# A change to a kernel

A Trainium2 kernel in raw Bass. Each change is traced through the code before it is run; then its result is given, and at the end why.

## The inputs

From the reference program:

~~~python
D_MODEL = 1024
BATCH = 1
SEQ = 1024
DEPTH = 1
DEC_BATCH = 8
DEC_SEQ = 8
PAST_LEN = 256
PAGE_SIZE = 128
N_META = 16
HEAD_DIM = 64
D_ATT = D_MODEL // 2
N_HEADS = D_ATT // HEAD_DIM
D_SSM = D_MODEL // 4
SSM_GROUP = 16
N_SSM_GROUPS = D_SSM // SSM_GROUP
SSM_STATE = 64
D_POOL = D_MODEL // 4
POOL_WINDOWS = (2, 4, 8, 16)
POOL_GROUP = D_POOL // len(POOL_WINDOWS)
POOL_BUF = max(POOL_WINDOWS) - 1
D_IN = 3 * D_ATT + N_HEADS + D_SSM + D_POOL
Q_BLOCK = 128
SCALE = HEAD_DIM ** -0.5
N_EXPERTS = 16
N_EXPERT_GROUPS = 4
EXPERTS_PER_GROUP = N_EXPERTS // N_EXPERT_GROUPS
TOP_K = 2
D_EXPERT = D_MODEL // 4
ALPHA = (2 * DEPTH) ** 0.25
BETA = (8 * DEPTH) ** -0.25
LN_EPS = 1e-5
NEG_INF = -1e30
DT_MIN = 1e-3
DT_MAX = 1e-1
kernel_name = 'hybrid_fox_s5_pool_moe_step'
~~~

## The kernel

This version passes the check below. Parts that the changes do not touch are left out, as marked.

~~~python
import math
from contextlib import ExitStack, contextmanager
import concourse.bass as bass
from concourse import mybir
F32 = mybir.dt.float32
I32 = mybir.dt.int32
ALU = mybir.AluOpType
ACT = mybir.ActivationFunctionType
AX = mybir.AxisListType.X
P = 128
D = 1024
KD = D // P
# ... lines 13 to 17 left out
NT = (TOK + P - 1) // P
# ... lines 19 to 34 left out
E, EG, DE = 16, 4, 256
# ... lines 36 to 38 left out
ALPHA = 2 ** 0.25
# ... lines 40 to 47 left out
        self.eng, self.sem, self.n = eng, sem, 0
# ... lines 49 to 52 left out
def bcast_rows(ap, n):
    return ap.rearrange("(a w) -> a w", a=1).to_broadcast([n, ap.shape[0]])
# ... lines 55 to 62 left out
def hybrid_step(nc, A, O):
    ctx = ExitStack()
    with ctx:
        def sb(name, shape, dt=F32):
            return ctx.enter_context(nc.sbuf_tensor(name, shape, dt))
        made = []
        def sem(name):
            made.append(nc.alloc_semaphore(name=name))
            return made[-1]
        @contextmanager
        def phase():
            made.clear()
            with ExitStack() as mem:
                with nc.Block() as block:
                    yield mem, block
            nc.clear_and_free_semaphores(list(made))
            nc.all_engine_barrier()
        duo = [ctx.enter_context(nc.psum_tensor(f"banks{2 * i}_{2 * i + 1}", [P, 1024], F32)) for i in range(4)]
        bank = [duo[i // 2][:, 512 * (i % 2):512 * (i % 2) + 512] for i in range(8)]
        score_slot = duo[0:2]
        ctx.enter_context(nc.allow_non_contiguous_dma(reason="small parameter vectors"))
# ... lines 84 to 88 left out
        gb = sb("gb", [P, 2, D])
# ... lines 90 to 145 left out
        with phase() as (mem, block):
            def tmp(name, shape):
                return mem.enter_context(nc.sbuf_tensor(name, shape, F32))
# ... lines 149 to 171 left out
            gbf = gb[:, :, :].rearrange("p a d -> p (a d)")
# ... lines 173 to 199 left out
            s_pc = sem("n_pool_chain")
# ... lines 201 to 204 left out
            s_mm = sem("m_chunk_projected")
# ... lines 206 to 249 left out
            s_gs = sem("r_gate_ready")
# ... lines 251 to 365 left out
            def _(pool):
                G = nc.gpsimd
                chain = Link(pool, s_pc)
# ... lines 369 to 402 left out
            def _(pe):
# ... lines 404 to 414 left out
                def project(c, u):
# ... lines 416 to 428 left out
                    last.then_inc(s_mm, 1)
                def first_tile(t):
# ... lines 431 to 433 left out
                    for u in range(2):
# ... lines 435 to 437 left out
                        if t == 2:
                            last.then_inc(s_mm, 1)
# ... lines 440 to 602 left out
                for m in range(2):
                    for c0, cn in CHUNKS_T:
                        if n >= 2:
                            pe.wait_ge(s_gs, n - 1)
# ... lines 607 to 612 left out
            def _(act):
# ... lines 614 to 630 left out
                def take(c, u):
                    n = unit_no[c, u]
                    act.wait_ge(s_mm, n + 1)
# ... lines 634 to 736 left out
                for m in range(2):
                    for c0, cn in CHUNKS_T:
# ... lines 739 to 741 left out
                        S.activation(gate[n % 2][:, 0:cn], bank[4 + n % 2][:, 0:cn], ACT.Sigmoid,
                                     bias=bg[:, m:m + 1]).then_inc(s_gs, 1)
                        n += 1
            @block.vector
            def _(dve):
# ... lines 747 to 749 left out
                def stats(t):
# ... lines 751 to 753 left out
                    V.bn_stats(st[s][:, 0:6], xin[s][:, 0:512])
                    link(V.bn_stats(st[s][:, 6:12], xin[s][:, 512:1024]))
# ... lines 756 to 814 left out
                def input_matrix():
                    for k in ("bre", "bim"):
                        dve.wait_ge(s_ld[k], 16)
                    def over_c(x, *shape):
                        return x.unsqueeze(2).to_broadcast([P, NPAIR, 16])
# ... lines 820 to 822 left out
                def block_matrices():
                    dve.wait_ge(s_pm0, 4)
                    for (powers, nk, base, dst, sign_im) in ((wback, L, Bbar, Wbd, 1), (pw, L + 1, Craw, CA, -1)):
                        pr = [t[:, 0:NPAIR * nk * 16].rearrange("p (q k c) -> p q k c", q=NPAIR, k=nk) for t in prod]
                        def power(r):
                            x = powers[:, r, :, :].rearrange("p k q -> p q k")
                            return x.unsqueeze(3).to_broadcast([P, NPAIR, nk, 16])
                        def per_c(r):
                            return base[:, r, :, :].unsqueeze(2).to_broadcast([P, NPAIR, nk, 16])
# ... lines 832 to 843 left out
                def turns():
# ... lines 845 to 848 left out
                    while n < CHP:
# ... lines 850 to 852 left out
                        cr = en[:, cur, :].unsqueeze(2).to_broadcast([P, NPAIR, m])
                        ci = en[:, cur + 1, :].unsqueeze(2).to_broadcast([P, NPAIR, m])
# ... lines 855 to 869 left out
                def gate_sums_():
# ... lines 871 to 875 left out
                    V.tensor_tensor_scan(cum[:, 0:NPR], ones_col[0:H, :].to_broadcast([H, NPR]), lf[:, 0:NPR],
# ... lines 877 to 886 left out
                def dt_rows():
                    dve.wait_ge(s_ld["ldt"], 16)
                    chain(V.tensor_copy(ldtx.rearrange("q (g p) -> q g p", g=2),
                                        ldt[:, :].unsqueeze(2).to_broadcast([NPAIR, 2, SSMN])))
# ... lines 891 to 964 left out
                def scan_states(q0):
# ... lines 966 to 968 left out
                    for r in range(2):
                        for q in range(q0, q0 + 4):
                            last = V.tensor_tensor_scan(XS[:, r, q, 1:CHP + 1],
                                                        par[:, MAG4, q:q + 1].to_broadcast([P, CHP]),
# ... lines 973 to 981 left out
                A4 = [pw[:, r, L, :].unsqueeze(2).to_broadcast([P, NPAIR, BS]) for r in range(2)]
# ... lines 983 to 1017 left out
                def gates(n):
                    m, (c0, cn) = n // 3, CHUNKS_T[n % 3]
                    dve.wait_ge(s_gs, n + 1)
# ... lines 1021 to 1055 left out
        h_all = xT[:, :, :].rearrange("p k t -> p (k t)").rearrange("p (t d) -> p t d", d=D)
# ... lines 1057 to 1063 left out
        w_r = sb("w_r", [P, KD, E])
        gcol = sb("gcol", [P, 2, KD])
# ... lines 1066 to 1071 left out
        with phase() as (mem, block):
            def tmp(name, shape):
                return mem.enter_context(nc.sbuf_tensor(name, shape, F32))
# ... lines 1075 to 1103 left out
            gflat = gb[:, :, :].rearrange("p a d -> p (a d)")
# ... lines 1105 to 1233 left out
            def _(sp):
                kp = O["k_prompt"][0, 0].rearrange("t h d -> t (h d)")
                ks = O["k_sample"].rearrange("b l t h d -> (b l t) (h d)")
                def rows(i):
                    if i >= 2:
                        sp.wait_ge(s_free, bank_of[i - 2, NT - 1, 1] + 1)
                    sp.dma_start(nb[i % 2], gate_sums[1:2, 2 * i:2 * i + 2, 0:NPR].to_broadcast([P, 2, NPR])
# ... lines 1241 to 1256 left out
                sp.dma_start(w_r[:, :, :], A["w_router"].rearrange("(k p) n -> p k n", p=P)).then_inc(s_pr, 16)
                sp.dma_start(gcol[:, 0, :], A["ln1_g"][0].rearrange("(k p) -> p k", p=P)).then_inc(s_pr, 16)
                sp.dma_start(gcol[:, 1, :], A["ln1_b"][0].rearrange("(k p) -> p k", p=P)).then_inc(s_pr, 16)
# ... lines 1260 to 1295 left out
                for t in range(NT):
                    sp.dma_start(h_all[:, t, :], x_park[t]).then_inc(s_xl, 16)
# ... lines 1298 to 1305 left out
            def _(pe):
# ... lines 1307 to 1375 left out
                def inverses(i, grp):
# ... lines 1377 to 1379 left out
                    for t in range(t0, t1):
                        q = nq(t)
                        for h in range(2):
                            last = T.matmul(b[HD * h:HD * h + HD, (t - t0) * P:(t - t0) * P + q],
                                            rl[0:q, 2 * t + h:2 * t + h + 1].to_broadcast([q, HD]),
# ... lines 1385 to 1603 left out
        with phase() as (mem, block):
# ... lines 1605 to 1640 left out
            assert at >= 2 * KD * DE and at + NOV * E + P <= NT * DA
            cursor = [o]
            def small(*shape):
                n = math.prod(shape)
                ap = arena[:, cursor[0]:cursor[0] + n]
                cursor[0] += n
                if len(shape) == 1:
                    return ap
                return ap.rearrange("p (a b) -> p a b", b=shape[1])
            NG4 = E // EG
            BATCH = ((0, 4), (4, 6), (6, 8), (8, 9))
            all1 = small(P)
            aff, biased, both = (small(NT, E) for _ in range(3))
            masked = biased
            sel = small(NT * 2, E).rearrange("p (t c) e -> p t c e", c=2)
            scr = small(NT * 2, E).rearrange("p (t c) e -> p t c e", c=2)
            rank, past = biased, scr[:, :, 0, :]
            prior = small(NT + 1, E)
            pairs = small(NT * NG4, 6)
            gscore, key4 = small(NT, NG4), small(NT, NG4)
            best = small(NT * NG4)
            wsum = small(NT)
            pref4, pref16, cap16, end16, e16, nth = small(NG4), small(E), small(E), small(E), small(E), small(NOV)
            tokrow, away = small(NT, 2), small(NT, 2)
            cnt, nov, upto_ = small(E), small(E), small(E)
# ... lines 1666 to 1671 stand in the diff
            DW = KD * DE
            w_gu = [vflat[:, 0:2 * DW], arena[:, 0:2 * DW]]
            w_dn = [arena[:, 2 * DW + DW * n:2 * DW + DW * (n + 1)] for n in range(5)]
            at = 7 * DW
            xg = [arena[:, at + D * n:at + D * (n + 1)] for n in range(2)]
            xr = arena[:, at + 2 * D:at + 3 * D]
            ys = [arena[:, at + D * (3 + n):at + D * (4 + n)] for n in range(2)]
            yr = arena[:, at + 5 * D:at + 6 * D]
            sil = [arena[:, at + 6 * D + 2 * CAP * n:at + 6 * D + 2 * CAP * (n + 1)] for n in range(2)]
            assert at + 6 * D + 4 * CAP <= AR
            mall = mixT[:, :, :].rearrange("p k t -> p (k t)")
            xall = mall[:, 0:5 * KD * CAP].rearrange("p (s k n) -> p s k n", s=5, k=KD)
            at = 5 * KD * CAP
            hid = [mall[:, at + 2 * CAP * n:at + 2 * CAP * (n + 1)].rearrange("p (j n) -> p j n", j=2) for n in range(6)]
            gate_src = A["w_gate"][0].rearrange("e (p k) f -> e p (k f)", p=P)
            up_src = A["w_up"][0].rearrange("e (p k) f -> e p (k f)", p=P)
            down_src = A["w_down"][0].rearrange("e (j p) d -> e p j d", p=P)
            SLOTS = 8
            ya = [arena[:, D * s:D * (s + 1)] for s in range(SLOTS)]
            yb = [arena[:, D * (SLOTS + s):D * (SLOTS + s + 1)] for s in range(SLOTS)]
            dg = [[vflat[:, P * (2 * t + c):P * (2 * t + c + 1)] for c in range(2)] for t in range(NT)]
            st2 = [mem.enter_context(nc.sbuf_tensor(f"ln2_st{s}", [P, 20], F32)) for s in range(SLOTS)]
            def turn_no(e):
                return e + e // 4 + 1
            def out_no(e):
                return e + e // 4
            B_HT, B_LG, B_SC, B_K, B_PT, B_OUT = 2, 4, 5, (6, 7), 6, 7
            LO, RK, TOT = 128, 192, 320
            s_k = [sem(f"d_keys_loaded{i}") for i in range(2)]
            s_vl = sem("d_values_loaded")
            s_zero = sem("d_cleared")
            s_cst = sem("d_constants")
            s_kt = sem("d_keys_turned")
            s_kc = sem("d_keys_copied")
            s_q = sem("d_new_keys_placed")
            s_sc = sem("d_scores")
            s_mx = sem("d_maxima")
            s_ex = sem("d_exponentials")
            s_rc = sem("d_inverse_sums")
            s_tt = sem("d_turned")
            s_tc = sem("d_turned_copied")
            s_pv = sem("d_weighted")
            s_wo = sem("d_weighted_scaled")
# ... lines 1715 to 1720 stand in the diff
            s_lr = sem("c_logits_shifted")
            s_wob = sem("c_out_weights_high")
            s_gb = [sem(f"c_gain_shift{n}") for n in range(2)]
            s_mm = sem("c_projected")
            s_res = sem("c_residual_added")
            s_v = sem("c_vector_chain")
            s_var = sem("c_variance")
            s_std = sem("c_std")
            s_nb = sem("c_bias")
            s_cen = sem("c_centred")
            s_gn = sem("c_gained")
            s_h = sem("c_h_ready")
            s_ht = sem("c_h_turned")
            s_hc = sem("c_hT_copied")
            s_lg = sem("c_logits")
            s_lc = sem("c_logits_taken")
            s_tl = sem("c_tables_loaded")
            s_tw = sem("e_warm_up")
            s_pc = sem("t_pool_chain")
            s_both = sem("t_choices")
            s_rk = sem("t_ranks")
            s_sl = sem("t_slots")
            s_sct = sem("t_rows_scattered")
            s_tb = sem("t_overflow_table")
            s_oi = sem("o_index_ready")
# ... lines 1746 to 1800 left out
            def _(sp):
# ... lines 1802 to 1835 left out
                    if g >= 1:
                        sp.wait_ge(s_xt, 2 * (5 * (g - 1)) + 2)
                    for n in range(4 if g else 2):
                        at = (4 * g + n) * CAP + MAIN
                        sp.dma_start(xr[REM * n:REM * (n + 1), :], x_slots[at:at + REM, :]).then_inc(s_xr, 16)
                def store(e):
                    sp.wait_ge(s_yA, out_no(e) + 1)
                    sp.wait_ge(s_yD, out_no(e) + 1)
                    sp.dma_start(y_park[e * CAP:e * CAP + MAIN, :], ys[e % 2]).then_inc(s_yo[e % 2], 16)
                def store_rest(g):
                    sp.wait_ge(s_yA, out_no(4 * g + 3) + 2)
                    sp.wait_ge(s_yD, out_no(4 * g + 3) + 2)
                    for n in range(4 if g + 1 < E // 4 else 2):
                        at = (4 * g + n) * CAP + MAIN
                        sp.dma_start(y_park[at:at + REM, :], yr[REM * n:REM * (n + 1), :]).then_inc(s_yr, 16)
                load_values(0)
                sp.dma_start(gb[:, 0, :], bcast_rows(A["ln1_g"][0], P)).then_inc(s_gb[0], 16)
                sp.dma_start(gb[:, 1, :], bcast_rows(A["ln1_b"][0], P)).then_inc(s_gb[1], 16)
                for d in range(1, 4):
                    load_keys(d)
                    load_values(d)
                sp.wait_ge(s_uc, 4)
                load_gate(0)
                load_up(0)
                load_gate(1)
# ... lines 1861 to 1867 stand in the diff
                load_rest(0)
                load_rows(0)
                load_rows(1)
                sp.wait_ge(s_tb, 1)
                load_down(2)
                load_down(3)
                load_down(4)
                for e in range(E):
                    if e % 4 == 0 and e // 4 + 1 < E // 4:
                        load_rest(e // 4 + 1)
                    if e >= 1 and e + 1 < E:
                        load_rows(e + 1)
                    if e + 2 < E:
                        load_gate(e + 2)
                    if e >= 5 and e % 4 == 1:
                        store_rest((e - 5) // 4)
                    for n in range(5, E):
                        if (n - 5) // 4 * 4 + 5 + (n - 5) % 4 // 2 == e:
                            load_down(n)
                    if e + 2 < E:
                        load_up(e + 2)
                    if e >= 1:
                        store(e - 1)
                store(E - 1)
                store_rest(E // 4 - 1)
# ... lines 1893 to 1906 left out
                for t in range(NT):
                    s = t % SLOTS
                    sp.wait_ge(s_y, t + 1)
                    if t == 0:
                        sp.dma_start(yp[0:P - META, :], h_all[META:P, t, :]).then_inc(s_o[s], 16)
                    elif t < NT - 1:
                        sp.dma_start(yp[t * P - META:(t + 1) * P - META, :], h_all[:, t, :]).then_inc(s_o[s], 16)
                    else:
                        sp.dma_start(yp[t * P - META:SEQ, :], h_all[0:META, t, :]).then_inc(s_o[s], 16)
                        sp.dma_start(O["y_sample"].rearrange("b t d -> (b t) d"),
                                     h_all[META:META + NSA, t, :]).then_inc(s_o[s], 16)
                for s in range(SLOTS):
                    sp.wait_ge(s_o[s], 16 * len(range(s, NT, SLOTS)) + (16 if s == (NT - 1) % SLOTS else 0))
            @block.tensor
            def _(pe):
                T = nc.tensor
                def project(t, quarter, ks=None):
                    if quarter == 0:
                        if t >= 1:
                            pe.wait_ge(s_res, t)
                        if t == NT - 1:
                            pe.wait_ge(s_uc, 4)
                    half = quarter // 2
                    if t == 0 and quarter == 2:
                        pe.wait_ge(s_wob, 16)
                    for k in ks or range(4 * (quarter % 2), 4 * (quarter % 2) + 4):
                        last = T.matmul(bank[half], mixT[:, k, t * P:(t + 1) * P],
# ... lines 1934 to 1939 stand in the diff
                        if t >= 1:
                            pe.wait_ge(s_hc, 2 * t - 1 + half)
                        for k in range(4):
                            kk = 4 * half + k
                            last = T.transpose(bank[B_HT + half][:, k * P:(k + 1) * P],
# ... lines 1945 to 1959 stand in the diff
                        for g in range(4):
                            last = T.matmul(bank[B_LG][32 * g:32 * (g + 1), 0:P], w_rg[:, 2 * g + k, :], hT[t % 2][:, 2 * g + k, :],
                                            start=(k == 0), stop=(k == 1), tile_position=(0, 32 * g))
                    last.then_inc(s_pa, 1)
                def route(t):
                    pe.wait_ge(s_pk, t + 1)
                    T.matmul(bank[B_LG][:, LO:LO + E], part[t % 2], pick[:, :], start=True, stop=True).then_inc(s_lg, 1)
                def ranks(b):
                    t0, t1 = BATCH[b]
                    w = (t1 - t0) * E
                    rows = min(P, TOK - t0 * P)
                    pe.wait_ge(s_ex, 3 if b == 0 else 4)
                    if b >= 1:
                        pe.wait_ge(s_sl, b)
                    pe.wait_ge(s_both, b + 1)
                    flat = both[0:rows, t0:t1, :].rearrange("p t e -> p (t e)")
                    T.matmul(bank[B_SC][:, RK:RK + w], before[0:rows, :], flat, start=True, stop=True)
                    T.matmul(bank[B_SC][:, TOT:TOT + w], all1[0:rows, :], flat, start=True, stop=True).then_inc(s_rk, 1)
                def turn_keys(d, i):
                    if d >= 1:
                        pe.wait_ge(s_k[i], 32 * d)
                    for c in range(2):
                        if i == 1:
                            pe.wait_ge(s_kc, 4 * d + c + 1)
                        elif d >= 1 and c == 0:
# ... lines 1985 to 2042 left out
                def body(i):
                    pe.wait_ge(s_ow, i * 48 + 48)
                    waited()
                    for t in range(NT):
                        n = i * NT + t
                        for half in range(2):
                            for k in range(4):
                                last = T.transpose(bank[4 + half][:, k * P:(k + 1) * P],
                                                   h_all[:, t, 4 * half + k::KD], ident[:, :])
# ... lines 2052 to 2089 left out
                        pe.wait_ge(s_yA, out_no(e))
                        pe.wait_ge(s_yD, out_no(e))
                    for half in range(2):
                        for j in range(2):
                            last = T.matmul(bank[6 + half], hid[e % 6][:, j, 0:MAIN],
                                            w_dn[e % 5][:, j * D + 512 * half:j * D + 512 * half + 512],
                                            start=(j == 0), stop=(j == 1))
                    last.then_inc(s_dn, 1)
                def down_rest(g):
                    pe.wait_ge(s_yA, out_no(4 * g + 3) + 1)
                    pe.wait_ge(s_yD, out_no(4 * g + 3) + 1)
                    for half in range(2):
                        for j in range(2):
                            for n in range(4):
                                e = 4 * g + n
                                last = T.matmul(bank[6 + half][REM * n:REM * (n + 1), :], hid[e % 6][:, j, MAIN:CAP],
                                                w_dn[e % 5][:, j * D + 512 * half:j * D + 512 * half + 512],
                                                start=(j == 0), stop=(j == 1), tile_position=(0, REM * n))
                    last.then_inc(s_dn, 1)
                for t in range(NT):
                    d, dec = t // 2, t < BS
                    if dec and t % 2 == 0:
                        turn_keys(d, 0)
                    if t >= 1:
                        turn(t - 1)
# ... lines 2115 to 2127 stand in the diff
                        route(t - 1)
                    if t == 7:
                        ranks(1)
                    project(t, 2)
                    if dec and t % 2:
                        turn_outputs(d)
                    if t == 5:
                        ranks(0)
                    if t < NT - 1:
                        project(t, 3)
                    else:
                        project(t, 3, (4, 5))
                        ranks(2)
                        project(t, 3, (6, 7))
                    if dec and t % 2 == 0:
                        scores(d)
                turn(NT - 1)
                route_parts(NT - 1)
                route(NT - 1)
                ranks(3)
                for n in range(8):
                    T.matmul(bank[n % 2], ident[:, :], mixT[:, 0, 0:512], start=True, stop=True)
                pe.wait_ge(s_xr, 64)
                turn_rows(0, xr)
                pe.wait_ge(s_xg[0], 16)
# ... lines 2153 to 2184 left out
                for t in range(NT):
# ... lines 2186 to 2192 left out
                    for half in range(2):
                        cols = slice(512 * half, 512 * half + 512)
                        for c, y in enumerate((ya, yb)):
                            last = T.matmul(duo[b][rows, cols], dg[t][c][rows, rows], y[s][rows, cols],
# ... lines 2197 to 2199 left out
            def _(act):
                S = nc.scalar
                def deviation(t):
                    s = t % 3
                    act.wait_ge(s_var, t + 1)
                    S.activation(ln[s][:, 15:16], ln[s][:, 14:15], ACT.Sqrt).then_inc(s_std, 1)
                def centre(t):
# ... lines 2207 to 2209 left out
                    S.activation(h_all[:, t, :], h_all[:, t, :], ACT.Identity, bias=ln[s][:, 17:18],
                                 scale=ln[s][:, 16:17]).then_inc(s_cen, 1)
# ... lines 2212 to 2218 left out
                def take_parts(t):
# ... lines 2220 to 2222 left out
                    S.copy(part[t % 2], bank[B_LG][:, 0:P]).then_inc(s_pk, 1)
# ... lines 2224 to 2259 left out
                S.activation(ln[2][:, 18:19], ident[:, 0:1], ACT.Sqrt).then_inc(s_tl, 1)
                x_turned(NT - 1)
                deviation(NT - 1)
                S.activation(ln[2][:, 19:20], ident[:, 0:1], ACT.Exp).then_inc(s_tl, 1)
# ... lines 2264 to 2333 left out
                for u in range(NT):
# ... lines 2335 to 2339 left out
                    S.activation(h_all[rows, u, :], h_all[rows, u, :], ACT.Identity, bias=st2[s][rows, 17:18],
                                 scale=st2[s][rows, 16:17]).then_inc(s_cen2, 1)
            @block.gpsimd
            def _(pool):
                G = nc.gpsimd
                chain = Link(pool, s_pc)
                imp = dict(allow_small_or_imprecise_dtypes=True)
                G.memset(qbd, 0.0)
                G.memset(new_q[0:64, :, :], 0.0)
                G.memset(new_rows[0:64, :], 0.0)
                G.memset(pick[:, :], 0.0)
                G.memset(w_rg[:, :, :], 0.0).then_inc(s_zero, 1)
                chain(G.memset(minus, -1.0))
                chain(G.affine_select(out=minus, in_=minus, compare_op=ALU.is_ge, fill=0.0, base=0,
                                      pattern=[[1, NK]], channel_multiplier=-1))
                chain(G.memset(all1, 1.0))
                chain(G.affine_select(out=before, in_=all1, compare_op=ALU.is_gt, fill=0.0, base=0,
                                      pattern=[[1, P]], channel_multiplier=-1))
                chain(G.iota(pref4, [[-1, NG4]], base=NG4, channel_multiplier=0, **imp))
                chain(G.iota(pref16, [[-1, E]], base=E, channel_multiplier=0, **imp))
                chain(G.iota(cap16, [[CAP, E]], base=0, channel_multiplier=0, **imp))
                chain(G.iota(end16, [[CAP, E]], base=CAP, channel_multiplier=0, **imp))
                chain(G.iota(e16, [[1, E]], base=1, channel_multiplier=0, **imp))
                chain(G.iota(nth, [[1, NOV]], base=1, channel_multiplier=0, **imp))
                chain(G.iota(tokrow, [[2 * P, NT], [1, 2]], base=E * CAP, channel_multiplier=2, **imp))
# ... lines 2365 to 2371 stand in the diff
                            G.indirect_dma_start(
# ... lines 2373 to 2379 stand in the diff
                        scatter(0)
                    if t == 6:
                        scatter(1)
                    if t == 7:
                        scatter(2)
                scatter(3)
                pool.wait_ge(s_tb, 1)
                def body(i):
                    for t in range(NT):
                        n = i * NT + t
                        pool.wait_ge(s_oA, n + 2)
                        pool.sem_inc(s_holdg, 1)
                        pool.wait_ge(s_oD, n + 2)
                        pool.sem_inc(s_holdg, 1)
                        pool.wait_ge(s_oi, n + 1)
                        pool.sem_inc(s_holdg, 1)
                        for c in range(2):
                            G.indirect_dma_start(out=y_park,
                                                 out_offset=bass.IndirectOffsetOnAxis(ap=ov_idx[:, c:c + 1], axis=0),
                                                 in_=ys[0], in_offset=None).then_inc(s_oy, 16)
                        pool.wait_ge(s_oy, n * 32 + 32)
                        pool.sem_inc(s_of, 1)
                overflow(pool, lambda: pool.sem_inc(s_of, 1), body, lambda n: None)
                def gather(t):
                    s = t % SLOTS
                    rows = min(P, TOK - t * P)
                    if t >= SLOTS:
                        pool.wait_ge(s_w1, t - SLOTS + 1)
                    for c, (dst, sm_) in enumerate(((ya, s_ya), (yb, s_yb))):
                        G.indirect_dma_start(out=dst[s][0:rows, :], out_offset=None, in_=y_park,
                                             in_offset=bass.IndirectOffsetOnAxis(ap=slot_i[0:rows, t, c:c + 1], axis=0)
                                             ).then_inc(sm_[s], 16)
                for n in range(2):
                    pool.wait_ge(s_yo[n], 16 * E // 2)
                pool.wait_ge(s_yr, 64 * E // 4)
                for t in range(SLOTS):
                    gather(t)
                pool.wait_ge(s_g2[1], 16)
                for t in range(NT):
                    rows = min(P, TOK - t * P)
                    pool.wait_ge(s_gn2, t + 1)
                    G.tensor_tensor(h_all[0:rows, t, :], h_all[0:rows, t, :], gb[0:rows, 1, :], ALU.add).then_inc(s_y, 1)
                    if t + SLOTS < NT:
                        gather(t + SLOTS)
            @block.vector
            def _(dve):
                V = nc.vector
                chain = Link(dve, s_v)
                def residual(t):
                    s = t % 3
                    dve.wait_ge(s_mm, t + 1)
# ... lines 2431 to 2438 stand in the diff
                def scale_shift(t):
                    s = t % 3
                    dve.wait_ge(s_std, t + 1)
                    chain(V.reciprocal(ln[s][:, 16:17], ln[s][:, 15:16]))
                    V.tensor_scalar(ln[s][:, 17:18], ln[s][:, 12:13], ln[s][:, 16:17], -1.0,
                                    ALU.mult, ALU.mult).then_inc(s_nb, 1)
                def gained(t):
                    dve.wait_ge(s_cen, t + 1)
                    V.tensor_tensor(h_all[:, t, :], h_all[:, t, :], gb[:, 0, :], ALU.mult).then_inc(s_gn, 1)
                def shift_logits(t):
                    s = t % 3
                    dve.wait_ge(s_nb, t + 1)
                    chain(V.scalar_tensor_tensor(shift_l[:, t, :], gsum[:, 0, :], ln[s][:, 17:18], gsum[:, 1, :],
                                                 ALU.mult, ALU.add))
                    dve.wait_ge(s_lg, t + 1)
                    V.scalar_tensor_tensor(shift_l[:, t, :], bank[B_LG][:, LO:LO + E], ln[s][:, 16:17], shift_l[:, t, :],
                                           ALU.mult, ALU.add).then_inc(s_lr, 1)
                def new_keys(d):
                    if d >= 1:
                        dve.wait_ge(s_sc, d)
                    V.tensor_copy(kT[:, :, :, PAST:NK].rearrange("p i a n -> p a i n"),
                                  ks_T[:, :, 16 * d:16 * d + 16].rearrange("p a (i n) -> p a i n", i=2)).then_inc(s_q, 1)
                def maxima(d):
                    dve.wait_ge(s_sc, d + 1)
                    if d >= 1:
                        dve.wait_ge(s_wo, d)
                    V.tensor_reduce(st[:, 0:1], bank[B_SC][:, 0:NK], AX, ALU.max, negate=True).then_inc(s_mx, 1)
# ... lines 2466 to 2485 left out
                def inner(x, n):
                    return x.unsqueeze(len(x.shape)).to_broadcast(list(x.shape) + [n])
                def outer(x, n):
                    return x.unsqueeze(1).to_broadcast([P, n, x.shape[1]])
# ... lines 2490 to 2495 left out
                def choose(b):
                    t0, t1 = BATCH[b]
# ... lines 2498 to 2512 left out
                    chain(V.tensor_reduce(gs.rearrange("p t g -> p (t g)"), pq, AX, ALU.max))
                    chain(V.tensor_reduce(bs, gs, AX, ALU.max))
                    weighted_hits(k4, gs, bs, pref4, n)
                    chain(V.tensor_reduce(bs, k4, AX, ALU.max))
                    tt(k4, k4, inner(bs, NG4), ALU.not_equal)
                    chain(V.scalar_tensor_tensor(m4, inner(g4, EG), NEG, b4, ALU.mult, ALU.add))
                    for c in range(2):
                        pick = sel[:, ts, c, :]
                        chain(V.tensor_reduce(bs, mk, AX, ALU.max))
                        weighted_hits(pick, mk, bs, pref16, n)
                        chain(V.tensor_reduce(bs, pick, AX, ALU.max))
# ... lines 2524 to 2527 left out
                def weights(b):
                    t0, t1 = BATCH[b]
                    n = t1 - t0
                    ts = slice(t0, t1)
                    tt(scr[:, ts, :, :], sel[:, ts, :, :], aff[:, ts, :].unsqueeze(2).to_broadcast([P, n, 2, E]), ALU.mult)
                    chain(V.tensor_reduce(wsel[:, ts, :], scr[:, ts, :, :], AX, ALU.add))
# ... lines 2534 to 2536 left out
                def slots(b):
                    t0, t1 = BATCH[b]
# ... lines 2539 to 2548 left out
                    tt(scr[:, ts, :, :], sel[:, ts, :, :], rank[:, ts, :].unsqueeze(2).to_broadcast([P, n, 2, E]), ALU.mult)
                    chain(V.tensor_reduce(slotf[:, ts, :], scr[:, ts, :, :], AX, ALU.add))
# ... lines 2551 to 2554 left out
                def overflow_table():
                    tt(cnt, prior[:, NT, :], cap16, ALU.subtract)
                    chain(V.tensor_scalar(nov, cnt, float(CAP), None, ALU.is_gt))
                    chain(V.tensor_tensor_scan(upto_, all1[:, 0:E], nov, 0.0, ALU.mult, ALU.add))
                    tt(hot, outer(upto_, NOV), inner(nth, E), ALU.is_equal)
                    tt(cnt, nov, e16, ALU.mult)
                    tt(hot, hot, outer(cnt, NOV), ALU.mult)
                    chain(V.tensor_reduce(ov_e[:, :], hot, AX, ALU.add))
                    tt(scr, sel, e16.unsqueeze(1).unsqueeze(1).to_broadcast([P, NT, 2, E]), ALU.mult)
                    chain(V.tensor_reduce(ov_of[:, :, :], scr, AX, ALU.add))
                    chain(V.scalar_tensor_tensor(ov_of[:, :, :], slotf[:, :, :], float(E * CAP), ov_of[:, :, :],
                                                 ALU.is_ge, ALU.mult))
                    V.tensor_scalar(ov_tab[:, :], ov_e[0:1, :], -1.0, 0.0, ALU.add, ALU.max)
                    V.tensor_copy(ov_n[:, :], upto_[0:1, E - 1:E]).then_inc(s_tb, 1)
                dve.wait_ge(s_zero, 1)
                dve.wait_ge(s_pc, 2)
                for half in range(2):
                    V.tensor_copy(qdiag[64 * half:64 * half + 64, :, :, TS * half:TS * half + TS],
                                  qs_T[64 * half:64 * half + 64, :, :].rearrange("p a (b n) -> p a b n", b=BS))
                for g in range(4):
                    V.tensor_copy(pick[32 * g:32 * g + E, :], ident[32 * g:32 * g + E, 32 * g:32 * g + E])
                V.tensor_copy(new_rows[0:TS, :], minus[0:TS, 0:TS])
                V.tensor_copy(new_rows[32:32 + TS, :], causal[32:32 + TS, 32:32 + TS])
                V.tensor_copy(new_q[32:32 + TS, :, :].rearrange("p b (h q) -> p b h q", h=H),
                              ident[32:32 + TS, 32:32 + TS].unsqueeze(1).unsqueeze(1).to_broadcast([TS, BS, H, TS]))
                V.tensor_copy(new_q[0:TS, :, :].rearrange("p b (h q) -> p b h q", h=H),
                              lfn[0:TS, :, :].unsqueeze(3).to_broadcast([TS, BS, H, TS]))
                V.tensor_copy(lf_q.rearrange("p s (h q) -> p s h q", h=H),
                              lc.unsqueeze(3).to_broadcast([P, BS * NPAGE, H, TS])).then_inc(s_cst, 1)
# ... lines 2584 to 2592 stand in the diff
                dve.wait_ge(s_gb[0], 16)
                for t in range(1, NT):
                    d, dec = t // 2, t < BS
                    if dec and t % 2:
                        maxima(d)
                    measure(t - 1)
                    scale_shift(t - 1)
                    gained(t - 1)
                    if dec and t % 2:
                        turned(d)
                    elif dec:
                        new_keys(d)
                    if t == 5:
                        choose(0)
                        weights(0)
                    if t == 6:
                        slots(0)
                    if t == 7:
                        slots(1)
                    shift_logits(t - 1)
                    if t == 6:
                        choose(1)
                        weights(1)
                    if t == 8:
                        choose(2)
                        weights(2)
# ... lines 2619 to 2630 stand in the diff
                def high(no, dst):
                    dve.wait_ge(s_dn, no + 1)
                    V.tensor_copy(dst[:, 512:D], bank[7]).then_inc(s_yD, 1)
                for e in range(E):
                    if e >= 5 and e % 4 == 1:
                        g = (e - 5) // 4
                        if g >= 1:
                            dve.wait_ge(s_yr, 64 * g)
                        high(out_no(4 * g + 3) + 1, yr)
                    if e >= 6:
                        dve.wait_ge(s_dn, out_no(4 * ((e - 6) // 4) + 3) + 2)
                    dve.wait_ge(s_si, e + 1)
                    dve.wait_ge(s_up, e + 1)
                    V.tensor_tensor(hid[e % 6].rearrange("p j n -> p (j n)"), sil[e % 2],
                                    bank[2 * (e % 2) + 1][:, 0:2 * CAP], ALU.mult).then_inc(s_hid, 1)
                    if e >= 1:
                        if e >= 3:
                            dve.wait_ge(s_yo[(e - 1) % 2], 16 * ((e - 1) // 2))
                        high(out_no(e - 1), ys[(e - 1) % 2])
                dve.wait_ge(s_yo[(E - 1) % 2], 16 * ((E - 1) // 2))
                high(out_no(E - 1), ys[(E - 1) % 2])
                dve.wait_ge(s_yr, 64 * (E // 4 - 1))
                high(out_no(E - 1) + 1, yr)
                def body(i):
                    for t in range(NT):
# ... lines 2656 to 2678 left out
                def gain(t):
                    rows = slice(0, min(P, TOK - t * P))
                    dve.wait_ge(s_cen2, t + 1)
                    V.tensor_tensor(h_all[rows, t, :], h_all[rows, t, :], gb[rows, 0, :], ALU.mult).then_inc(s_gn2, 1)
                dve.wait_ge(s_g2[0], 16)
                for t in range(NT):
# ... lines 2685 to 2687 left out
                    V.scalar_tensor_tensor(h_all[rows, t, :], h_all[rows, t, :], ALPHA, duo[t % 4][rows, :],
                                           ALU.mult, ALU.add).then_inc(s_sum, 1)
                    dve.wait_ge(s_sum, t + 1)
                    V.bn_stats(st2[s][rows, 0:6], h_all[rows, t, 0:512])
                    chain2(V.bn_stats(st2[s][rows, 6:12], h_all[rows, t, 512:1024]))
# ... lines 2693 to 2725 left out
~~~

## The check

Each version is built for the chip and then run in the instruction-level simulator with its race detector on. The run must end, and the outputs must be finite and agree with the reference within bounds. A version can fail by a data race, a semaphore race, a deadlock, NaN or inf, wrong values, a read of memory that it has not written, or a refusal by the build. The simulator fills memory that was never written with NaN and refuses most reads of bytes that still belong to an earlier tile.

## Change 1, to the kernel above

~~~diff
--- before.py
+++ after.py
@@ -1666,6 +1666,7 @@
             assert cursor[0] <= W_O_AT, cursor[0]
             w_rg = mem.enter_context(nc.sbuf_tensor("w_rg", [P, KD, 32], F32))
             gsum = mem.enter_context(nc.sbuf_tensor("gsum", [P, 2, E], F32))
+            w_rb = mem.enter_context(nc.sbuf_tensor("w_rb", [P, KD, E], F32))[:, :, :]
             pick = mem.enter_context(nc.sbuf_tensor("pick", [P, E], F32))
             shift_l = mem.enter_context(nc.sbuf_tensor("shift_l", [P, NT, E], F32))
             ln = [mem.enter_context(nc.sbuf_tensor(f"ln1_st{s}", [P, 20], F32)) for s in range(3)]
@@ -1715,6 +1716,8 @@
             s_ot = sem("d_outputs_turned")
             s_uc = sem("d_outputs")
             s_gs = sem("c_gain_sums")
+            s_hv = sem("c_last_row_shifted_by_vector")
+            s_mh = sem("c_last_row_first_half_projected")
             s_gk = sem("c_gain_sums_taken")
             s_pa = sem("c_logit_parts")
             s_pk = sem("c_logit_parts_taken")
@@ -1861,7 +1864,8 @@
                 load_up(1)
                 load_down(0)
                 load_down(1)
-                sp.wait_ge(s_h, NT)
+                sp.wait_ge(s_h, NT - 1)
+                sp.wait_ge(s_hv, 1)
                 sp.dma_start(gb[:, 0, :], bcast_rows(A["ln2_g"][0], P)).then_inc(s_g2[0], 16)
                 sp.dma_start(gb[:, 1, :], bcast_rows(A["ln2_b"][0], P)).then_inc(s_g2[1], 16)
                 sp.wait_ge(s_sct, 16 * 2 * NT)
@@ -1934,6 +1938,8 @@
                                         w_oh[half][:, k, :], start=(k == 0), stop=(k == KD - 1))
                     if quarter == 3 and k == KD - 1:
                         last.then_inc(s_mm, 1)
+                    if t == NT - 1 and quarter == 1 and k == KD - 1:
+                        last.then_inc(s_mh, 1)
                 def turn(t):
                     pe.wait_ge(s_res, t + 1)
                     for half in range(2):
@@ -1945,15 +1951,16 @@
                                                h_all[:, t, kk * P:(kk + 1) * P], ident[:, :])
                         last.then_inc(s_ht, 1)
                 def gain_sums():
-                    for n in range(2):
-                        for k in range(KD):
-                            last = T.matmul(bank[B_LG][:, E * n:E * (n + 1)], gcol[:, n, k:k + 1].to_broadcast([P, P]),
-                                            w_r[:, k, :], start=(k == 0), stop=(k == KD - 1))
-                    last.then_inc(s_gs, 1)
+                    pe.wait_ge(s_pc, 3)
+                    pe.wait_ge(s_gk, 2)
+                    T.matmul(bank[B_LG][:, 0:KD * 32], all1, w_rg[:, :, :].rearrange("p k e -> p (k e)"),
+                             start=True, stop=True)
+                    T.matmul(bank[B_LG][:, KD * 32:KD * 32 + KD * E], all1, w_rb.rearrange("p k e -> p (k e)"),
+                             start=True, stop=True).then_inc(s_gs, 1)
                 def route_parts(t):
                     pe.wait_ge(s_hc, 2 * t + 2)
                     if t == 0:
-                        pe.wait_ge(s_gk, 2)
+                        pe.wait_ge(s_gk, 4)
                     else:
                         pe.wait_ge(s_lr, t)
                     for k in range(2):
@@ -2115,13 +2122,13 @@
                     project(t, 0)
                     if dec and t % 2:
                         turn_probabilities(d)
-                    if t == 0:
-                        gain_sums()
-                    else:
+                    if t >= 1:
                         route_parts(t - 1)
                     if dec and t % 2 == 0:
                         turn_keys(d, 1)
                     project(t, 1)
+                    if t == 0:
+                        gain_sums()
                     if dec and t % 2:
                         weigh(d)
                     if t >= 1:
@@ -2365,7 +2372,9 @@
                 chain(G.iota(dump[:, :], [[1, 2]], base=E * CAP + 2 * TP, channel_multiplier=2, **imp))
                 def scatter(b):
                     pool.wait_ge(s_sl, b + 1)
-                    pool.wait_ge(s_h, BATCH[b][1])
+                    pool.wait_ge(s_h, min(BATCH[b][1], NT - 1))
+                    if BATCH[b][1] == NT:
+                        pool.wait_ge(s_hv, 1)
                     for t in range(*BATCH[b]):
                         rows = min(P, TOK - t * P)
                         for c in range(2):
@@ -2373,7 +2382,7 @@
                                 out=x_slots, out_offset=bass.IndirectOffsetOnAxis(ap=slot_i[0:rows, t, c:c + 1], axis=0),
                                 in_=h_all[0:rows, t, :], in_offset=None).then_inc(s_sct, 16)
                 pool.wait_ge(s_gb[1], 16)
-                for t in range(NT):
+                for t in range(NT - 1):
                     pool.wait_ge(s_gn, t + 1)
                     G.tensor_tensor(h_all[:, t, :], h_all[:, t, :], gb[:, 1, :], ALU.add).then_inc(s_h, 1)
                     if t == 5:
@@ -2431,8 +2440,18 @@
                     V.scalar_tensor_tensor(h_all[:, t, :], h_all[:, t, :], ALPHA, duo[0][:, :], ALU.mult, ALU.add).then_inc(s_res, 1)
                 def measure(t):
                     s = t % 3
-                    dve.wait_ge(s_res, t + 1)
-                    V.bn_stats(ln[s][:, 0:6], h_all[:, t, 0:512])
+                    if t < NT - 1:
+                        dve.wait_ge(s_res, t + 1)
+                        V.bn_stats(ln[s][:, 0:6], h_all[:, t, 0:512])
+                    else:
+                        dve.wait_ge(s_mh, 1)
+                        chain(V.scalar_tensor_tensor(h_all[:, t, 0:512], h_all[:, t, 0:512], ALPHA, duo[0][:, 0:512],
+                                                     ALU.mult, ALU.add))
+                        V.bn_stats(ln[s][:, 0:6], h_all[:, t, 0:512])
+                        dve.wait_ge(s_mm, t + 1)
+                        V.scalar_tensor_tensor(h_all[:, t, 512:1024], h_all[:, t, 512:1024], ALPHA, duo[0][:, 512:1024],
+                                               ALU.mult, ALU.add).then_inc(s_res, 1)
+                        dve.wait_ge(s_res, t + 1)
                     chain(V.bn_stats(ln[s][:, 6:12], h_all[:, t, 512:1024]))
                     chain(V.bn_aggr(ln[s][:, 12:14], ln[s][:, 0:12]))
                     V.tensor_scalar_add(ln[s][:, 14:15], ln[s][:, 13:14], EPS).then_inc(s_var, 1)
@@ -2584,9 +2603,14 @@
                 new_keys(0)
                 V.tensor_tensor(w_rg[:, :, 0:E], w_r[:, :, :], gcol[:, 0, :].unsqueeze(2).to_broadcast([P, KD, E]),
                                 ALU.mult).then_inc(s_gk, 1)
+                V.tensor_tensor(w_rb, w_r[:, :, :], gcol[:, 1, :].unsqueeze(2).to_broadcast([P, KD, E]),
+                                ALU.mult).then_inc(s_gk, 1)
                 dve.wait_ge(s_gs, 1)
-                V.tensor_copy(gsum[:, :, :], bank[B_LG][:, 0:2 * E].rearrange("p (n e) -> p n e", n=2)).then_inc(s_gk, 1)
-                dve.wait_ge(s_gk, 2)
+                V.tensor_reduce(gsum[:, 0, :], bank[B_LG][:, 0:KD * 32].rearrange("p (k e) -> p e k", k=KD)[:, 0:E, :],
+                                AX, ALU.add).then_inc(s_gk, 1)
+                V.tensor_reduce(gsum[:, 1, :], bank[B_LG][:, KD * 32:KD * 32 + KD * E].rearrange("p (k e) -> p e k", k=KD),
+                                AX, ALU.add).then_inc(s_gk, 1)
+                dve.wait_ge(s_gk, 4)
                 dve.wait_ge(s_pc, 12)
                 V.tensor_copy(prior[:, 0, :], cap16)
                 residual(0)
@@ -2619,12 +2643,15 @@
                         slots(2)
                     if dec and t % 2:
                         outputs(d)
-                    residual(t)
+                    if t < NT - 1:
+                        residual(t)
                 measure(NT - 1)
                 scale_shift(NT - 1)
                 shift_logits(NT - 1)
                 choose(3)
                 gained(NT - 1)
+                dve.wait_ge(s_gn, NT)
+                V.tensor_tensor(h_all[:, NT - 1, :], h_all[:, NT - 1, :], gb[:, 1, :], ALU.add).then_inc(s_hv, 1)
                 slots(3)
                 weights(3)
                 overflow_table()
~~~

### Trace

**Step 1. The hunks.**
- Adds `w_rb`, [P, KD, E] fp32, 8·16·4 = 512 B per partition.
- Adds semaphores `s_hv` and `s_mh`.
- SP: the `ln2` loads into `gb` wait for `s_h` ≥ NT-1 and `s_hv` ≥ 1.
- `project`: `s_mh` rises after quarter 1 of the last tile (bank 0).
- `gain_sums`: two matmuls into bank 4, columns 0:256 and 256:384, waiting on `s_pc` 3 and `s_gk` 2. `route_parts(0)` waits for `s_gk` 4.
- `gain_sums` moves behind `project(0, 1)`.
- `scatter`: the `s_h` limit is capped and batch 3 adds an `s_hv` wait. The Pool add loop loses its last tile.
- `measure(NT-1)` does the residual by halves.
- DVE set-up: `w_rb` product and two reductions, with `s_gk` reaching 4.
- DVE tail: no `residual(NT-1)` in the loop, and a new add reading `gb[:, 1, :]` that increments `s_hv`.

**Step 2. Constants.** `BATCH` ends at 9, so NT = 9 and the last tile is t = 8. In `sp.wait_ge(s_h, NT - 1)` the value is 8, and the Pool loop gives exactly 8 increments. Space: the total cannot be formed because the allocations are left out, and 512 B is small.

**Step 3. Is `all1` written before PE reads it?** Pool's chain counts: memset `minus` 1, `affine_select` 2, `chain(G.memset(all1, 1.0))` 3. The tally through `before` 4, five iotas to `e16` 9, `nth` 10, `tokrow` 11 and `dump` 12 matches `dve.wait_ge(s_pc, 12)`. So `pe.wait_ge(s_pc, 3)` covers `all1`.

**Step 4. Are `w_rg` and `w_rb` complete?** Pool clears all 32 columns and raises `s_zero`; DVE waits for it, then writes columns 0:16 with `s_gk` 1 and `w_rb` with `s_gk` 2. PE waits for 2, which puts both products and the clear before its reads. Operands are SBUF fp32, and the output is PSUM.

**Step 5. Arithmetic of the new sums.** The first matmul gives, in every output partition, the sum over p of `w_rg[p, k, e]` at column 32k+e; 256 columns. The second gives 128 columns at 256..383. Both fit in 512. Each has `start=True`; by the Trainium skill's PSUM page the second clears bits in the bank, not data, and nothing accumulates, so the first result stays. The reduction views 0:256 as [P, 32, 8], keeps e in 0:16 and reduces k, giving [P, 16] for `gsum[:, 0, :]`. The second view is [P, 16, 8]. These equal the old sums, with `gcol[:, 0]` and `gcol[:, 1]`.

**Step 6. Bank 4 traffic.** DVE reads after `s_gs` 1, attached to the second matmul. The next printed PE write of bank 4 is `route_parts(0)`, gated by `s_gk` 4, the count after both reductions. Counts are 1, 2 from the products and 3, 4 from the reductions, all on DVE, so no other increment can stand in. The gate holds.

**Step 7. Does moving `gain_sums` make a cycle?** At t = 0 PE now passes `turn_keys(0, 1)` first, waiting for `s_kc` 1 and 2. DVE stands at `dve.wait_ge(s_gs, 1)`. Could DVE be the one that copies keys? Nothing printed between `new_keys(0)` and `residual(0)` does so, and `residual(0)` needs `s_mm` 1 from PE beyond that same wait; the earlier program would then have stalled too. The copying lines on ACT are left out. `project(0, 1)` has no wait. `s_gk` 2 depends on Pool and DVE set-up only. No cycle is visible.

**Step 8. The split residual.** At t = 8, `project(8, 1)` uses k = 4..7 into bank 0; its last k is 7, so `s_mh` rises once. DVE then reads bank 0 columns while PE writes bank 1 in quarters 2 and 3: different banks. Before that, quarter 0 waited for `s_res` 8, which `residual(7)` supplies. `chain` orders the first half before `bn_stats`; the second half waits for `s_mm` 9, raises `s_res` to 9, and its statistics wait for that. `turn(8)` waits for `s_res` 9, behind both halves. The warm-up matmuls into banks 0 and 1 come after `turn(8)`.

**Step 9. Can DVE stall before reaching that residual?** In iteration 8, `slots(2)` needs `ranks(2)`, which PE issues inside `project(8, 3)`, without needing `s_res` 9. `ranks(2)` needs `s_both` 3 from `choose(2)`, issued earlier. This runs to its end. `measure(8)` then finds `s_mh` and later `s_mm` 9.

**Step 10. Scatter.** The limits are 4, 6, 8, 8; the third is met by Pool's add of tile 7. Batch 3 waits for `s_sl` 4, `s_h` 8 and `s_hv` 1. DVE issues the `s_hv` add before `slots(3)`, so no cycle arises. The rows of tile 8 are final before they are scattered.

**Step 11. The moved add: its `h_all` operand.** `gained(8)` raises `s_gn` to 9, and `dve.wait_ge(s_gn, NT)` orders the in-place update after it. That operand is covered.

**Step 12. The moved add: its `gb[:, 1, :]` operand.** Who writes it? SP: `sp.dma_start(gb[:, 1, :], bcast_rows(A["ln1_b"][0], P)).then_inc(s_gb[1], 16)`. Who waits? Pool: `pool.wait_ge(s_gb[1], 16)`, which formerly guarded every reader. DVE prints only `dve.wait_ge(s_gb[0], 16)`, which is the other DMA's semaphore. Is DVE ordered through Pool? After its wait Pool raises `s_h` and `s_sct`; the printed waiters on these are SP and Pool. The `s_pc` counts DVE uses are raised before Pool's wait. `s_gn` is DVE's own. `s_cen` 9 comes from ACT; its waits (2207-2209) are left out, but centring precedes the shift and has no use for `gb`.

**Step 13. Does the SP queue order it?** `gb[:, 0]` is issued before `gb[:, 1]`, so its completion says nothing about the later one. Later key loads on SP do reach DVE by way of `s_k`, PE and `s_sc`. The Trainium skill's DMA page says completion is not FIFO per issuing engine and that the dependable order is the DMA's own completion semaphore. It also says an increment lands after every earlier write of that SDMA engine, so later loads that use all 16 engines would in practice imply landing. In time, the load finishes long before tile 8, so values should be right. As for declared order, no printed wait joins this DMA to the DVE read. Hidden DVE lines might hold one, but the earlier DVE had no printed use of `gb[:, 1]`.

**Step 14. The overwriting side.** SP waits for `s_hv`, raised by the reader, before loading `ln2_b`; the write after the read is ordered. Only the read after the first load is open.

**Step 15. Weighing.** Gain sums, split residual, bank use, scatter and semaphore counts close. One fault stands: DVE reads `gb[:, 1, :]` behind `s_gb[0]` alone. The forecast is a data race between the `ln1_b` load and the final DVE add, with values otherwise right. The doubt is whether the detector accepts order through later SP loads.

Verdict before the run: it fails with a data race (chance of passing: 30 in 100).

### Result

The version passed the check. It also gave the right result on a Trainium2 chip.

## Why change 1 passed

A near version deadlocked:

~~~text
DeadlockException: Deadlock detected!
simulate(): machine quiescent with 33 timeline(s) still parked — deadlock:
  core 0 I-5709: parked on SemWait { wait: SyncWait { sync_type: semaphore, id: 135, ant_name: Some("c_h_ready"), wait_mode: sem_ge_imm, wait_value: Some(9), wait_reg: None }, receive_overhead_ns: 0 }
  core 0 I-6616: parked on SemWait { wait: SyncWait { sync_type: semaphore, id: 175, ant_name: Some("e_rest_rows_loaded"), wait_mode: sem_ge_imm, wait_value: Some(64), wait_reg: None }, receive_overhead_ns: 29 }
[cut]
~~~

From that version to this one (the hunks that bear on the fault; 4 others are left out):

~~~diff
--- before.py
+++ after.py
@@ -1864,5 +1865,6 @@
                 load_down(0)
                 load_down(1)
-                sp.wait_ge(s_h, NT)
+                sp.wait_ge(s_h, NT - 1)
+                sp.wait_ge(s_hv, 1)
                 sp.dma_start(gb[:, 0, :], bcast_rows(A["ln2_g"][0], P)).then_inc(s_g2[0], 16)
                 sp.dma_start(gb[:, 1, :], bcast_rows(A["ln2_b"][0], P)).then_inc(s_g2[1], 16)
~~~

The last tile's two handovers hold. Pool's shift loop now makes NT - 1 = 8 increments of `s_h`, and DVE shifts tile 8 and raises `s_hv`. SP waits with `sp.wait_ge(s_h, NT - 1)` and `sp.wait_ge(s_hv, 1)` before it overwrites `gb`.

The near version kept `sp.wait_ge(s_h, NT)`. Its message shows `c_h_ready` parked at `wait_value: Some(9)`, a count that 8 increments never reach. SP stopped there, so `load_rest(0)` never ran, and the wait for `e_rest_rows_loaded` at 64 is PE's `pe.wait_ge(s_xr, 64)`.

The other risky access is DVE's read of `gb[:, 1, :]` without a wait on `s_gb[1]`. An indirect order likely covers it: SP issues the `ln1_b` load, then `load_keys(d)`. PE waits `pe.wait_ge(s_k[i], 32 * d)`, its scores raise `s_sc`, and DVE waits in `dve.wait_ge(s_sc, d + 1)`. The Trainium skill's DMA page says a semaphore increment lands only after every earlier write of that SDMA engine, across queues. This covers the load if the key loads use every engine that the `ln1_b` load used; their shapes are not printed.

The split residual holds by `s_mh` for bank 0 and `s_mm` for bank 1.

The trace in hindsight. Steps 13 and 15 went wrong; step 12 is right that DVE has no wait on `s_gb[1]` and no printed order through Pool. Step 13 ends "no printed wait joins this DMA to the DVE read", although it had just named the route through `s_k`, PE and `s_sc`. It assumed that only a wait on `s_gb[1]` counts as order. The SP issue sequence, `pe.wait_ge(s_k[i], 32 * d)` and the DVE wait on `s_sc` are printed, and the strongly ordered increment cited in the same step supports the route when the engine sets match. Absence of FIFO completion between DMAs does not cancel that rule. The passing run agrees, but does not show which edge its detector used, and settles nothing about the chip; the separate chip run gave the right result.

Step 15 therefore ranked as a fault what step 13 had found likely ordered. Step 2 correctly counted the 8 increments against SP's wait, which is the line that the near version lacked. Steps 8 and 9 also close the split residual correctly.

To carry over. When an operation moves to another engine, recount every waiter on its old semaphore, and for each operand also follow indirect order through later DMAs on the same queue, checking that they use every SDMA engine of the earlier one, before calling a race.
